# A change to a kernel

A Trainium2 kernel in raw Bass. Each change is traced through the code before it is run; then its result is given, and at the end why.

## The inputs

From the reference program:

~~~python
D_MODEL = 1024
BATCH = 1
SEQ = 1024
DEPTH = 1
N_FOX_HEADS = 8
FOX_HEAD_DIM = 64
FOX_WIDTH = N_FOX_HEADS * FOX_HEAD_DIM
N_DIFF_HEADS = 4
DIFF_QK_DIM = 64
DIFF_V_DIM = 2 * DIFF_QK_DIM
DIFF_QK_WIDTH = N_DIFF_HEADS * 2 * DIFF_QK_DIM
DIFF_WIDTH = N_DIFF_HEADS * DIFF_V_DIM
MIX_WIDTH = FOX_WIDTH + DIFF_WIDTH
IN_SIZES = (FOX_WIDTH, FOX_WIDTH, FOX_WIDTH, N_FOX_HEADS,
            DIFF_QK_WIDTH, DIFF_QK_WIDTH, DIFF_WIDTH)
IN_WIDTH = sum(IN_SIZES)
IN_SPLITS = tuple(int(v) for v in np.cumsum(IN_SIZES)[:-1])
ROPE_THETA = 500000.0
ROPE_DIM = DIFF_QK_DIM // 4
D_FF = 2816
FFN_RESIDUAL_WEIGHT = 0.5
Q_BLOCK = 128
RMS_EPS = 1e-6
DEPTH_2 = 2
CHUNK = 64
N_META = 16
EPS = 1e-6
N_EVEN = (DEPTH_2 + 1) // 2
N_ODD = DEPTH_2 // 2
CONV_W = 4
LRU_WIDTH = D_MODEL
LRU_BLOCKS = 4
LRU_BLOCK = LRU_WIDTH // LRU_BLOCKS
RG_LRU_C = 8.0
SSD_WIDTH = D_MODEL
SSD_HEAD_DIM = 64
SSD_HEADS = SSD_WIDTH // SSD_HEAD_DIM
SSD_GROUPS = 2
SSD_HPG = SSD_HEADS // SSD_GROUPS
def setup_inputs(seed=0):
    out = dict(first_inputs(seed))
    for name, value in second_inputs(seed + 1).items():
        if name != "x":
            out[name + "_2"] = value
    return out
def setup_inputs(seed=0):
    import zlib
    import numpy as np
    out = dict(_drawn_inputs(seed))
    spreads = {}
    factors = {'ffn1_post_g': 3.858,
     'mix_post_g': 3.456,
     'fox_forget_b': 8.0,
     'diff_lambda_q1': 8.0,
     'diff_subln_g': 4.391,
     'ffn2_pre_g': 5.502,
     'ffn2_post_g': 7.944,
     'lru_b_a_2': 8.0,
     'lru_b_x_2': 5.633,
     'ssd_d_2': 4.597,
     'ssd_norm_2': 2.852,
     'odd_norm_2': 3.24}
    for name, (base, spread) in spreads.items():
        noise = np.random.default_rng([zlib.crc32(name.encode()), seed]).standard_normal(out[name].shape)
        drawn = base * np.exp(spread * noise) if base else spread * noise
        out[name] = __import__('jax').numpy.asarray(drawn.astype(out[name].dtype))
    for name, factor in factors.items():
        out[name] = (out[name] * factor).astype(out[name].dtype)
    return out
~~~

## The kernel

This version passes the check below. Parts that the changes do not touch are left out, as marked.

~~~python
import itertools
import math
import concourse.bass as bass
from concourse import mybir
import numpy as np
D = 1024
T1 = 1024
META = 16
T2 = T1 + META
TK = 9 * 128
EPS = 1e-6
NEG = -1e30
HALVES = [(0, 512), (512, 1024)]
CHUNKS = [(0, 352), (352, 704), (704, 1040)]
# ... lines 15 to 56 left out
UNIT_AT = {name: n for n, name in enumerate(UNITS)}
# ... lines 58 to 62 left out
for _name, _w in [("ffn1_pre_g", 8), ("ffn1_post_g", 8), ("mix_pre_g", 8), ("mix_post_g", 8),
                  ("ffn2_pre_g", 8), ("ffn2_post_g", 8), ("even_norm_2", 8), ("odd_norm_2", 8),
                  ("final_norm_2", 8), ("lru_conv_w_2", 32), ("lru_conv_b_2", 8), ("lru_b_a_2", 8),
# ... lines 66 to 71 left out
MATS = ["ident", "ones", "rot"]
MATS2 = ["triu", "low", "ntri", "nones"]
class Sig:
    def __init__(self, handle, planned):
        self.h, self.planned, self.n, self.vals = handle, planned, 0, {}
    def up(self, key, by=1):
        self.n += by
        assert key not in self.vals
        self.vals[key] = self.n
        return self.h, by
    def val(self, key):
        return 1 if self.planned is None else self.planned[key]
class Sigs:
# ... lines 85 to 92 left out
    def up(self, name, key, by=1):
        return self[name].up(key, by)
# ... lines 95 to 102 left out
class Eng:
    def __init__(self, x, S, K):
        self.x, self.S, self.K = x, S, K
        self.seen, self.banks, self.held = {}, {}, {}
        self.nlate = self.nw = 0
    def wait_ge(self, name, key):
        sig = self.S[name]
        v = sig.val(key)
        if self.seen.get(name, 0) < v:
            self.seen[name] = v
            self.x.wait_ge(sig.h, v)
    def bank(self, b):
        for name, key in self.banks.get(b, ()):
            self.wait_ge(name, key)
class Buffers:
    def __init__(self, nc, ctx):
        self.nc = nc
        base = 16512
        at = self.at
# ... lines 122 to 142 left out
        f0 = o
        self.fxh, self.fxl = at("fxh", [8, T1], F32R, x0), at("fxl", [8, T1], F32R, x0 + 32768)
        self.rs1 = [at("rs1a", [256], F32, x0 + 65536), at("rs1b", [256], F32, f0 + 73728)]
        self.lam, self.lams = at("mlam", [256], F32, x0 + 65536), at("lams", [8], F32, f0 + 74752)
        self.acc = at("acc", [8, T1], F32, f0)
        self.hh, self.hl = at("hh", [4, T1], F32R, f0 + 32768), at("hl", [4, T1], F32R, f0 + 49152)
        self.t = [at(f"t{n}", [512], F32, f0 + off + 2048 * i)
                  for n, (off, i) in enumerate((off, i) for off in (65536, 57344, 40960) for i in range(4))]
        q0 = f0 + 32768
        self.ot = at("ot", [8, T1], F32, f0)
# ... lines 153 to 171 left out
        self.uh, self.ul = at("uh", [2, T2], F32R, f0), at("ul", [2, T2], F32R, f0 + 8320)
        self.yh, self.yl = at("yh", [2, T2], F32R, f0 + 16640), at("yl", [2, T2], F32R, f0 + 24960)
        self.lxin = [at("lxin0", [T2 + 8], F32, f0 + 33280), at("lxin1", [T2 + 8], F32, f0 + 70720)]
        self.lu = [at(f"lu{i}", [T2], F32, f0 + 37472 + 4160 * i) for i in range(2)]
        self.lb = [at(f"lb{i}", [T2], F32, f0 + 45792 + 4160 * i) for i in range(4)]
        self.lsm = at("lsm", [64], F32, f0 + 62432)
        self.lz = [at(f"lz{i}", [352], F32, f0 + 62688 + 1408 * i) for i in range(2)]
        self.lg = at("lg", [T2], F32, f0 + 66560)
        self.ldec, self.ltmp = at("ldec", [16], F32, f0 + 74784), at("ltmp", [64], F32, f0 + 47104)
# ... lines 181 to 188 stand in the diff
        self.sdt = at("sdt", [9, 16], F32, f0 + 62720)
        self.sxin = [at("sxin0", [T2 + 8], F32, f0 + 63296), at("sxin1", [T2 + 8], F32, r0)]
        self.scv = [at("scv0", [T2], F32, f0 + 67488), at("scv1", [T2], F32, r0 + 4192)]
        self.sz = [at(f"sz{i}", [352], F32, r0 + 8352 + 1408 * i) for i in range(2)]
        self.szin = [at(f"szin{i}", [T2], F32, f0 + 4160 * i) for i in range(8)]
        p = x0
# ... lines 195 to 216 left out
        many = iter(range(f0 + 33280, f0 + 33280 + 29 * 1408, 1408))
# ... lines 218 to 223 left out
        self.oot = at("oot", [8, T2], F32, f0)
        p = f0 + 33280
# ... lines 226 to 248 left out
    def at(self, name, shape, dt, off):
        return self.nc.alloc_sbuf_tensor_at(name, [128] + shape, dt, offset=off)
    def v(self, name, i=0):
        c = VEC[name] + i
        return self.vec[:, c:c + 1]
    def m(self, name):
        if name in MATS2:
            i = MATS2.index(name)
            return self.mat2[:, i * 128:(i + 1) * 128]
        i = MATS.index(name)
        return self.mat[:, i * 128:(i + 1) * 128]
    def bank(self, b, n=512, p0=0, p1=128):
        return self.ps[p0:p1, b * 512:b * 512 + n]
# ... lines 262 to 270 left out
    S, K = sp.S, sp.K
# ... lines 272 to 279 left out
    S, K = act.S, act.K
# ... lines 281 to 287 left out
def pool_units(pool, i):
    S, K = pool.S, pool.K
    while pool.nw <= min(i, NUNITS - 1):
        n = pool.nw
        pool.wait_ge("w_hi", n)
        pool.x.tensor_tensor(K.wlo[n % 3][:, :], K.raw[n % 2][:, :], K.whi[n % 3][:, :],
                             ALU.subtract).then_inc(*S.up("w_lo", n))
        pool.nw += 1
# ... lines 296 to 304 left out
def pe_product(pe, out, K, part, key, wait=None):
    S = pe.S
    for k in range(K):
# ... lines 308 to 313 left out
        if k == K - 1:
            last.then_inc(*S.up("pe_group", key))
# ... lines 316 to 320 left out
def dve_rsqrt(dve, K, tag, st, p, n, dim, factor):
    S = dve.S
    R, V = K.t[2 + 2 * p][:, 0:n], K.t[5][:, 0:n]
# ... lines 324 to 334 left out
class Late:
    def __init__(self, tag, c, pre, banks, dest, post=None, factor=1.0, ready=None, gates=(), xfree=(), back=None,
                 destfree=(), second=False):
# ... lines 338 to 340 left out
        self.second = second
        if second:
            c0, c1 = self.cols = CHUNKS[c]
# ... lines 344 to 362 left out
def even_tiles(K, c):
    return [(K.lr[c], 0, CHUNKS[c][1] - CHUNKS[c][0])]
def even_norms():
    return [Late("n4", c, "even_norm_2", (c, (5, 7, 0)[c]), even_tiles, "ffn2_post_g", 0.5,
                 lambda k, c=c: ("dve_acc", (2, 10, k, min(c, 1))), [("pe_group", ("d", 2, 9, 7, 1))],
                 [("pe_group", ("u", 2, 21, 1))],
                 destfree=[("pool_ffn", (2, 21, 1)), ("dve_ffn", ("us", 2, 21, 1))], second=True) for c in range(3)]
def norm_tiles(K, L, st):
    c0, c1 = L.cols if st else L.acols
    V, R = (K.lv[L.c], K.ly[L.c]) if L.second else (K.t[5 + 2 * L.c], K.t[4 + 2 * L.c])
    return V[:, 0:c1 - c0], R[:, 0:c1 - c0]
def rows_of(K, L, k):
    c0, c1 = L.cols
    return K.res[:, k, c0:c1] if L.second else K.res[:, k, META + c0:META + c1]
def high_of(K, L, k):
    c0, c1 = L.cols
    return (K.xh if L.second else K.fxh)[:, k, c0:c1]
# ... lines 380 to 385 stand in the diff
    else:
        e.wait_ge("late_y", (L.tag, k))
def act_square(act, L, st, k):
    S, K = act.S, act.K
    q = act.nlate
    act.nlate += 1
    if st:
        rows_ready(act, L, k)
        src = rows_of(K, L, k)
    else:
        act.wait_ge(*L.ready(k))
        src = K.acc[:, k, L.acols[0]:L.acols[1]]
    n = L.cols[1] - L.cols[0] if st else L.acols[1] - L.acols[0]
    if k == 0:
        for g in L.gates:
# ... lines 401 to 407 stand in the diff
    pe.nlate += 1
    b = L.banks[st]
    n = L.cols[1] - L.cols[0] if st else L.acols[1] - L.acols[0]
# ... lines 411 to 417 stand in the diff
        pe.banks[b] = [("late_root", (L.tag, st, "v"))]
def dve_variance(dve, L, st):
    S, K = dve.S, dve.K
    V, R = norm_tiles(K, L, st)
    dve.wait_ge("pe_late", (L.tag, st))
    if st and L.post is not None:
# ... lines 424 to 426 left out
def act_root(act, L, st):
    S, K = act.S, act.K
    V, R = norm_tiles(K, L, st)
# ... lines 430 to 435 left out
def dve_root(dve, L, st):
    S, K = dve.S, dve.K
    V, R = norm_tiles(K, L, st)
# ... lines 439 to 450 left out
    for i, (tile, o, n) in enumerate(pieces):
        key = (L.tag, 1, "r") if i == len(pieces) - 1 else (L.tag, 1, "r", i)
        dve.x.scalar_tensor_tensor(tile[:, 0:n], V[:, o:o + n], 1.5, R[:, o:o + n], ALU.add,
                                   ALU.mult).then_inc(*S.up("late_root", key))
def dve_apply(dve, L, k):
    S, K = dve.S, dve.K
    c0, c1 = L.acols
# ... lines 458 to 466 left out
    S, K = act.S, act.K
# ... lines 468 to 473 left out
    S, K = dve.S, dve.K
# ... lines 475 to 484 left out
    for L in norms:
# ... lines 486 to 489 left out
def pe_ffn(pe, f, norms, after):
    S, K = pe.S, pe.K
# ... lines 492 to 494 left out
        for c, (c0, c1) in enumerate(HALVES):
# ... lines 496 to 505 left out
        S.freed[ig] = "pe_group", ("g", f, j, 1)
        S.freed[iu] = "pe_group", ("u", f, j, 1)
    def down_group(b, c, ft, wh, wl):
        nonlocal nb
        c0, c1 = HALVES[c]
        pb = 4 + nb % 4
        nb += 1
        def part(k):
            o = k * 512 + ft % 4 * 128
            s = (2 * b + k) % 4
            return wh[:, o:o + 128], wl[:, o:o + 128], K.hh[:, s, c0:c1], K.hl[:, s, c0:c1]
# ... lines 517 to 521 left out
    def down(b):
        for h in range(2):
            i, wh, wl = pe_unit(pe, f"D{f}.{b}.{h}")
            for fi in range(4):
                for c in range(2):
                    down_group(b, c, 4 * h + fi, wh, wl)
# ... lines 528 to 544 left out
def ffn_places(e, f, gate_up, down_group, units, after):
# ... lines 546 to 550 left out
    for b in range(11):
        at_gate_up(2 * b)
        if b:
            for h in range(2):
                units(e, UNIT_AT[f"D{f}.{b - 1}.{h}"] + 1)
                for fi in range(4):
                    for c in range(2):
                        down_group(b - 1, c, 4 * h + fi)
# ... lines 559 to 568 left out
def act_ffn(act, f, norms, after):
    S, K = act.S, act.K
    def gate_up(j, c):
        c0, c1 = HALVES[c]
# ... lines 573 to 581 left out
        act.x.activation(K.hh[:, s, c0:c1], eb, ACT.Copy).then_inc(*S.up("act_ffn", ("hh", f, j, c)))
    ffn_places(act, f, gate_up, lambda b, c, ft: None, act_units, after)
def dve_ffn(dve, f, norms, after):
    S, K = dve.S, dve.K
    nb = 0
    def scaled(out, b, c, what, j):
        pieces = side_tiles(K, c)
        for i, (tile, o, n) in enumerate(pieces):
            key = (what, f, j, c) if i == len(pieces) - 1 else (what, f, j, c, i)
            dve.x.tensor_tensor(out[:, o:o + n], K.bank(b)[:, o:o + n], tile[:, 0:n],
                                ALU.mult).then_inc(*S.up("dve_ffn", key))
# ... lines 593 to 609 left out
        c0, c1 = HALVES[c]
# ... lines 611 to 614 left out
            dve.x.tensor_copy(acc, pp).then_inc(*S.up("dve_acc", (f, b, ft, c)))
        else:
            dve.x.tensor_tensor(acc, acc, pp, ALU.add).then_inc(*S.up("dve_acc", (f, b, ft, c)))
    ffn_places(dve, f, gate_up, down_group, lambda e, i: None, after)
def pool_ffn(pool, f, norms, after):
    S, K = pool.S, pool.K
    def gate_up(j, c):
        c0, c1 = HALVES[c]
        s = j % 4
        pool.wait_ge("act_ffn", ("hh", f, j, c))
        if j == 2 and c == 0:
            late_done(pool, norms)
        pool.x.tensor_tensor(K.hl[:, s, c0:c1], K.t[2 * c + 1][:, :], K.hh[:, s, c0:c1],
                             ALU.subtract).then_inc(*S.up("pool_ffn", (f, j, c)))
    ffn_places(pool, f, gate_up, lambda b, c, ft: None, pool_units, after)
def act_in(act, norms):
    S, K = act.S, act.K
    act_units(act, UNIT_AT["U1.0"])
    act.wait_ge("dve_lru", "e1")
    act.x.activation(K.ltmp[:, 8:16], K.ltmp[:, 8:16], ACT.Exp).then_inc(*S.up("act_lru", "e1"))
    for L in norms:
# ... lines 636 to 644 left out
    for L in norms:
# ... lines 646 to 727 left out
class IntoMixerPool:
# ... lines 729 to 734 left out
    def end(self):
        pool_units(self.pool, UNIT_AT["IN.24"] + 2)
# ... lines 737 to 785 left out
class IntoEvenDve:
# ... lines 787 to 795 left out
    def end(self):
# ... lines 797 to 819 left out
        K = dve.K
        dve.wait_ge("dve_lru", "n8")
        dve.x.tensor_copy(K.lsm[:, 32:48], K.ldec[:, :]).then_inc(*dve.S.up("dve_lru", "decay"))
        dve_first(dve, 0)
        for k in range(8):
            dve_apply(dve, d, k)
            if k:
# ... lines 827 to 836 stand in the diff
    def __init__(self, pool, norms):
        self.pool, self.norms = pool, norms
    def begin(self):
        pass
    def beside(self, ft):
        pass
    def end(self):
        pool, K = self.pool, self.pool.K
        pool_units(pool, UNIT_AT["E.8"])
        pool.wait_ge("pe_group", ("d", 2, 10, 7, 1))
        pool.wait_ge("dve_ffn", ("mul", 2, 21, 1))
        for ti in range(2):
            pool.x.memset(K.lxin[ti][:, 0:3], 0.0).then_inc(*pool.S.up("pool_lru", ("zero", ti)))
# ... lines 850 to 1028 left out
def pe_mixer(pe, norms, after):
    S, K = pe.S, pe.K
    PS = K.ps
    def gate(c):
        c0, c1 = HALVES[c]
# ... lines 1034 to 1038 left out
        S.freed[i] = "pe_group", ("gate", c)
    def project(t):
        for w, (which, u) in enumerate(MIX_PROJ):
# ... lines 1042 to 1059 left out
        c0, c1 = HALVES[0]
# ... lines 1061 to 1152 left out
            last = pe.x.matmul(PS[64 * i:64 * i + 64, 2560:3072], K.m("ones")[:, 0:64], sum_tile(K, t, c)[:, i, :])
# ... lines 1154 to 1170 left out
        c0, c1 = HALVES[c]
# ... lines 1172 to 1178 left out
    def var(t, c, r):
        pe.bank(2 * r)
        pe.wait_ge("act_mix", ("square", t, c))
        pe.x.matmul(K.bank(2 * r), K.m("ones"), K.mb[:, 0, :]).then_inc(*S.up("pe_mix", ("var", t, c)))
# ... lines 1183 to 1218 left out
    c0, c1 = HALVES[1]
# ... lines 1220 to 1226 left out
        S.freed[i] = "pe_group", ("out", f, 1)
        pe_out_step(pe, after, f)
    pe_out_end(pe, after)
def act_mixer(act, norms, after):
    S, K = act.S, act.K
    PS = K.ps
    late_done(act, norms)
    def project(t):
        for w, (which, u) in enumerate(MIX_PROJ):
# ... lines 1236 to 1295 left out
    def square(t, c):
        c0, c1 = HALVES[c]
        act.wait_ge("dve_mix", ("sum", t, c))
        act.x.activation(K.mb[:, 0, :], K.ot[:, t, c0:c1], ACT.Square).then_inc(*S.up("act_mix", ("square", t, c)))
    def var(t, c, r):
        R, V = K.mb[:, 0, :], K.mb[:, 1, :]
# ... lines 1302 to 1306 left out
        (c0, c1), (k0, k1) = HALVES[c], PARTS[p]
# ... lines 1308 to 1355 left out
def dve_mixer(dve, norms, after):
    S, K = dve.S, dve.K
    PS = K.ps
# ... lines 1359 to 1364 left out
    dve.x.tensor_scalar(K.mones[:, :], K.m("ones"), -1.0, None, ALU.mult).then_inc(*S.up("dve_mix", "ones"))
    for c, (c0, c1) in enumerate(HALVES):
# ... lines 1367 to 1374 left out
        for w, (which, u) in enumerate(MIX_PROJ):
# ... lines 1376 to 1396 left out
        c0, c1 = HALVES[0]
# ... lines 1398 to 1414 left out
        c0, c1 = HALVES[c]
# ... lines 1416 to 1422 left out
        c0, c1 = HALVES[c]
# ... lines 1424 to 1433 left out
        c0, c1 = HALVES[c]
# ... lines 1435 to 1446 left out
    def root(t, c):
        c0, c1 = HALVES[c]
        o = K.ot[:, t, c0:c1]
        R, V = K.mb[:, 0, :], K.mb[:, 1, :]
# ... lines 1451 to 1496 left out
    c0, c1 = HALVES[1]
# ... lines 1498 to 1502 left out
def pool_mixer(pool, A, norms):
    S, K = pool.S, pool.K
    pool.wait_ge("ld_meta", 0)
    for c, (c0, c1) in enumerate(((0, META + 512), (META + 512, T2))):
# ... lines 1507 to 1509 left out
    def project(t):
        for w, (which, u) in enumerate(MIX_PROJ):
            pool_units(pool, UNIT_AT[mixer_unit(t, u)] + 1)
            for c in range(2):
# ... lines 1514 to 1517 left out
                if c:
                    pool_units(pool, UNIT_AT[mixer_unit(t, u)] + 2)
                yield
    def rows():
        for f in range(8):
            pool_units(pool, UNIT_AT[f"OUT.{f}"] + 1)
# ... lines 1524 to 1547 left out
        c0, c1 = HALVES[c]
# ... lines 1549 to 1557 left out
        (c0, c1), (k0, k1) = HALVES[c], PARTS[p]
# ... lines 1559 to 1590 left out
    for f in range(8):
        pool_units(pool, UNIT_AT[f"OUT.{f}'"] + 1)
    pool_units(pool, UNIT_AT["OUT.7'"] + 2)
def even_places(e, first, conv_in, conv, out_rows, gate, recur, z_unit, finish=lambda g, tj: None):
    for g in range(4):
        if g:
            for ti in range(2):
                if (g, ti) != (1, 1):
                    conv_in(g, ti)
                conv(g, ti)
            gate(g, 0)
            for hh in range(2):
                out_rows(g - 1, hh)
# ... lines 1604 to 1610 left out
        finish(g, 1)
    z_unit(0)
    z_unit(1)
    for hh in range(2):
        out_rows(3, hh)
FIRST = ("E.0", "E.1", "E.8")
FIRST_BANK = {"E.0": (0, 1, 2), "E.1": (3, 4, 3), "E.8": (6, 5, 7)}
# ... lines 1618 to 1628 stand in the diff
    for c, (c0, c1) in enumerate(CHUNKS):
        b = banks[c]
        pe.bank(b)
        pe_product(pe, K.bank(b, c1 - c0), 8, eight(K, wh, wl, c0, c1), (name, c))
        pe.banks[b] = [freed(c)]
    S.freed[i] = "pe_group", (name, 2)
def gate_free(g, tj):
    if tj:
        return [("dve_conv", (2 * g, 3))]
    return [("dve_lru", ("gate", g - 1, 0))] if g else []
def pe_even(pe, norms):
    S, K = pe.S, pe.K
    def first():
        freed = {"E.0": lambda c: ("dve_lru", ("xin", 0, c)), "E.1": lambda c: ("dve_lru", ("xin", 1, c)),
                 "E.8": lambda c: ("dve_lru", ("silu", 0, 0, c))}
        for c, (c0, c1) in enumerate(CHUNKS):
            for name in FIRST:
                i, wh, wl = pe_unit(pe, name)
                b = FIRST_BANK[name][c]
# ... lines 1648 to 1658 left out
    def conv_in(g, ti):
        tile = 2 * g + ti
        pe_unit3(pe, f"E.{tile}", conv_banks(ti), lambda c: ("dve_lru", ("xin", tile, c)))
    def gate(g, tj):
        pe_unit3(pe, f"E.{8 + 2 * g + tj}", gate_banks(g, tj), lambda c: ("dve_lru", ("silu", g, tj, c)))
    def recur(g, tj):
# ... lines 1665 to 1669 left out
        for which in range(2):
            for c, (c0, c1) in enumerate(CHUNKS):
# ... lines 1672 to 1676 left out
                pe_product(pe, K.bank(b, c1 - c0), 2, part, ("L", g, tj, which, c))
                pe.banks[b] = [("act_lru", ("sig", g, tj, which, c))]
        if tj:
            S.freed[i] = "pe_group", ("L", g, 1, 1, 2)
    def out_rows(g, hh):
        i, wh, wl = pe_unit(pe, f"EO.{g}.{hh}")
        for tj in range(2):
# ... lines 1684 to 1690 stand in the diff
                pe.bank(b)
                pe_product(pe, K.bank(b, c1 - c0), 2, part, ("EO", g, 4 * hh + fi, c))
                pe.banks[b] = [("dve_rows", (g, 4 * hh + fi, c))]
        S.freed[i] = "pe_group", ("EO", g, 4 * hh + 3, 2)
    def z_unit(k):
        pe_unit3(pe, f"E.{16 + k}", conv_banks(k), lambda c: ("dve_z", (k, c)))
    even_places(pe, first, conv_in, lambda g, ti: None, out_rows, gate, recur, z_unit)
def act_even(act, norms):
    S, K = act.S, act.K
# ... lines 1700 to 1702 left out
    def sigmoid(g, tj, c):
        c0, c1 = CHUNKS[c]
        act.wait_ge("dve_lru", ("gs", g, tj, c))
        act.x.activation(K.bank(gate_banks(g, tj)[c], c1 - c0), gate_tile(K, tj)[:, c0:c1],
                         ACT.Sigmoid).then_inc(*S.up("act_lru", ("sg", g, tj, c)))
    def first():
# ... lines 1709 to 1712 left out
        conv(0, 0)
        act_units(act, UNIT_AT["L.0"])
        conv(0, 1)
# ... lines 1716 to 1720 left out
    def conv(g, ti):
        tile = 2 * g + ti
        act.wait_ge("dve_conv", (tile, 3))
        if g:
            act.wait_ge("pe_group", ("L", g - 1, 1, 1, 2))
        act.x.activation(K.uh[:, ti, :], K.lu[ti][:, :], ACT.Copy).then_inc(*S.up("act_lru", ("uh", g, ti)))
# ... lines 1727 to 1732 left out
    def recur(g, tj):
        tile = 2 * g + tj
        act_units(act, UNIT_AT[f"L.{g}"] + 1)
        for which, dst, bname in ((0, R_, "lru_b_a_2"), (1, I_, "lru_b_x_2")):
            if (g, tj) != (0, 0):
                pg, pt = (g, 0) if tj else (g - 1, 1)
                act.wait_ge("dve_lru", ("ir" if which == 0 else "scan", pg, pt))
            for c, (c0, c1) in enumerate(CHUNKS):
# ... lines 1741 to 1745 left out
        act.wait_ge("dve_lru", "decay")
# ... lines 1747 to 1753 left out
        act.wait_ge("dve_lru", ("clip", g, tj))
# ... lines 1755 to 1758 left out
        act.wait_ge("dve_lru", ("half", g, tj))
        act.x.activation(R_, R_, ACT.Exp, scale=0.5).then_inc(*S.up("act_lru", ("mult", g, tj)))
    def finish(g, tj):
        act.wait_ge("dve_lru", ("gate", g, tj))
# ... lines 1763 to 1765 left out
    def out_rows(g, hh):
        act_units(act, UNIT_AT[f"EO.{g}.{hh}"] + 1)
        act_units(act, UNIT_AT[f"EO.{g}.{hh}"] + 2)
    def z_unit(k):
        nonlocal nz
        act_units(act, UNIT_AT[f"E.{16 + k}"] + 1)
        for c, (c0, c1) in enumerate(CHUNKS):
            z = K.lzs[nz % 2][:, 0:c1 - c0]
            act.wait_ge("dve_z", (k, c))
            act.x.activation(z, z, ACT.Silu).then_inc(*S.up("act_z", (k, c)))
            nz += 1
        act_units(act, UNIT_AT[f"E.{16 + k}"] + 2)
# ... lines 1778 to 1783 stand in the diff
                        ALU.add).then_inc(*S.up("dve_conv", (key, 0)))
    for k in range(1, 4):
        dve.wait_ge("dve_conv", (key, k - 1))
        dve.x.scalar_tensor_tensor(out, x[:, k:k + T2], K.v(wname, nw * k + tile), out, ALU.mult,
                                   ALU.add).then_inc(*S.up("dve_conv", (key, k)))
class Decay:
    def __init__(self, dve):
        self.dve, self.S, self.n = dve, dve.S, 0
        K = dve.K
        self.L, self.E1, self.Z, self.Z2 = [K.ltmp[:, 8 * i:8 * i + 8] for i in range(4)]
        self.AC, self.N8 = K.ldec[:, 0:8], K.ldec[:, 8:16]
        self.lam = K.vec[:, VEC["lru_lambda_2"]:VEC["lru_lambda_2"] + 8]
    def step(self, i):
        self.n += 1
        i.then_inc(*self.S.up("dve_lru", ("decay", self.n)))
        self.dve.wait_ge("dve_lru", ("decay", self.n))
    def begin(self):
        dve, step, S, L, E1, Z, Z2, AC = self.dve, self.step, self.S, self.L, self.E1, self.Z, self.Z2, self.AC
        step(dve.x.tensor_scalar(L, self.lam, -1.0, None, ALU.mult))
        dve.x.tensor_tensor(E1, L, self.lam, ALU.min).then_inc(*S.up("dve_lru", "e1"))
# ... lines 1804 to 1809 left out
    def end(self):
        dve, step, S, L, Z, Z2, AC = self.dve, self.step, self.S, self.L, self.Z, self.Z2, self.AC
# ... lines 1812 to 1817 left out
        dve.x.tensor_scalar(self.N8, AC, -1.0, None, ALU.mult).then_inc(*S.up("dve_lru", "n8"))
def dve_xin(dve, g, ti, c, b):
    S, K = dve.S, dve.K
    tile = 2 * g + ti
    c0, c1 = CHUNKS[c]
    dve.wait_ge("pe_group", (f"E.{tile}", c))
    if g:
        dve.wait_ge("dve_conv", (tile - 2, 3))
        if ti == 0:
            dve.wait_ge("dve_lru", ("gate", g - 1, 1))
    dve.x.tensor_tensor(K.lxin[ti][:, 3 + c0:3 + c1], K.bank(b, c1 - c0), K.lr[c][:, 0:c1 - c0],
                        ALU.mult).then_inc(*S.up("dve_lru", ("xin", tile, c)))
def dve_gate(dve, g, tj, c):
    S, K = dve.S, dve.K
    c0, c1 = CHUNKS[c]
# ... lines 1833 to 1835 left out
    dve.x.tensor_tensor(gate_tile(K, tj)[:, c0:c1], K.bank(gate_banks(g, tj)[c], c1 - c0), K.lr[c][:, 0:c1 - c0],
                        ALU.mult).then_inc(*S.up("dve_lru", ("gs", g, tj, c)))
# ... lines 1838 to 1841 left out
def dve_first(dve, c):
    dve_first_root(dve, c)
    for ti in range(2):
        dve_xin(dve, 0, ti, c, FIRST_BANK[f"E.{ti}"][c])
    dve_gate(dve, 0, 0, c)
def dve_even(dve, norms):
    S, K = dve.S, dve.K
    R_, I_, A_, L_ = (t[:, :] for t in K.lb)
    nz = 0
    def silu(g, tj, c):
        G = gate_tile(K, tj)
        c0, c1 = CHUNKS[c]
        dve.wait_ge("act_lru", ("sg", g, tj, c))
        dve.x.tensor_tensor(G[:, c0:c1], K.bank(gate_banks(g, tj)[c], c1 - c0), G[:, c0:c1],
                            ALU.mult).then_inc(*S.up("dve_lru", ("silu", g, tj, c)))
    def first():
# ... lines 1858 to 1868 stand in the diff
        for c in range(3):
            dve_xin(dve, g, ti, c, conv_banks(ti)[c])
    def conv(g, ti):
        tile = 2 * g + ti
        for c in range(3):
            dve.wait_ge("dve_lru", ("xin", tile, c))
        if g:
            dve.wait_ge("pool_lru", ("iu", g - 1, ti))
            dve.wait_ge("pool_lru", ("ul", g - 1, ti))
        dve_conv4(dve, K.lu[ti][:, :], K.lxin[ti], "lru_conv_w_2", 8, "lru_conv_b_2", tile, tile)
# ... lines 1879 to 1883 left out
    def recur(g, tj):
        dve.wait_ge("act_lru", ("tanh", g, tj))
        dve.x.tensor_scalar(L_, L_, 1e-18, None, ALU.max).then_inc(*S.up("dve_lru", ("clip", g, tj)))
        dve.wait_ge("act_lru", ("ln1", g, tj))
        dve.x.tensor_tensor(R_, R_, L_, ALU.subtract).then_inc(*S.up("dve_lru", ("half", g, tj)))
        dve.wait_ge("pool_lru", ("iu", g, tj))
        dve.wait_ge("act_lru", ("mult", g, tj))
        dve.x.tensor_tensor(I_, I_, R_, ALU.mult).then_inc(*S.up("dve_lru", ("ir", g, tj)))
        dve.wait_ge("dve_lru", ("ir", g, tj))
        dve.x.tensor_tensor_scan(L_, A_, I_, 0.0, ALU.mult, ALU.add).then_inc(*S.up("dve_lru", ("scan", g, tj)))
        dve.wait_ge("dve_lru", ("scan", g, tj))
        dve.x.tensor_tensor(L_, L_, gate_tile(K, tj), ALU.mult).then_inc(*S.up("dve_lru", ("gate", g, tj)))
# ... lines 1896 to 1902 stand in the diff
    def z_unit(k):
        nonlocal nz
        for c, (c0, c1) in enumerate(CHUNKS):
            if nz >= 2:
                dve.wait_ge(f"st_z{nz % 2}", nz - 2)
            dve.wait_ge("pe_group", (f"E.{16 + k}", c))
            dve.x.tensor_tensor(K.lzs[nz % 2][:, 0:c1 - c0], K.bank(conv_banks(k)[c], c1 - c0), K.lr[c][:, 0:c1 - c0],
                                ALU.mult).then_inc(*S.up("dve_z", (k, c)))
            nz += 1
    even_places(dve, first, conv_in, conv, out_rows, gate, recur, z_unit)
def pool_even(pool, A, norms):
    S, K = pool.S, pool.K
    nz = 0
    def first():
        late_done(pool, norms)
        pool_units(pool, UNIT_AT["E.3"])
        conv(0, 0)
        pool_units(pool, UNIT_AT["L.0"])
        conv(0, 1)
    def conv_in(g, ti):
        pool_units(pool, UNIT_AT[f"E.{2 * g + ti}"] + 1)
        pool_units(pool, UNIT_AT[f"E.{2 * g + ti}"] + 2)
    def conv(g, ti):
        pool.wait_ge("act_lru", ("uh", g, ti))
        pool.x.tensor_tensor(K.ul[:, ti, :], K.lu[ti][:, :], K.uh[:, ti, :],
                             ALU.subtract).then_inc(*S.up("pool_lru", ("ul", g, ti)))
    def gate(g, tj):
        pool_units(pool, UNIT_AT[f"E.{8 + 2 * g + tj}"] + 1)
        if not tj:
            pool_units(pool, UNIT_AT[f"L.{g}"] + 1)
    def recur(g, tj):
        pool_units(pool, UNIT_AT[f"L.{g}"] + 1)
        if tj:
            pool_units(pool, UNIT_AT[f"L.{g}"] + 3)
# ... lines 1937 to 1942 stand in the diff
    def out_rows(g, hh):
        pool_units(pool, UNIT_AT[f"EO.{g}.{hh}"] + 1)
        pool_units(pool, UNIT_AT[f"EO.{g}.{hh}"] + 2)
    def z_unit(k):
        nonlocal nz
        pool_units(pool, UNIT_AT[f"E.{16 + k}"] + 1)
        for c, (c0, c1) in enumerate(CHUNKS):
# ... lines 1950 to 1952 left out
        pool_units(pool, UNIT_AT[f"E.{16 + k}"] + 2)
    even_places(pool, first, conv_in, conv, out_rows, gate, recur, z_unit)
# ... lines 1955 to 1964 left out
def pe_ssd_in(pe):
    S, K = pe.S, pe.K
    PS = K.ps
    held = []
    def flush():
        k = held.pop(0)
        src = K.scv[k % 2] if k < 8 else None
        pe.wait_ge("act_ssd", ("silu", k))
        for part in range(3):
# ... lines 1974 to 1976 left out
            for j, (t0, n) in enumerate(bs):
                s_ = src[:, t0:t0 + n] if k < 8 else K.sbc[:, k - 8, t0:t0 + n]
# ... lines 1979 to 1981 left out
    for k in range(12):
        pe_unit3(pe, f"E.{24 + k}", (0, 1, 2), lambda c: ("dve_ssd", ("xin", k, c)))
# ... lines 1984 to 2001 left out
def act_ssd_in(act):
    S, K = act.S, act.K
    nz = 6
    for k in range(12):
# ... lines 2006 to 2011 left out
        act.wait_ge("dve_conv", (("s", k), 3))
        act.x.activation(C_ if k < 8 else K.sbc[:, k - 8, :], C_, ACT.Silu).then_inc(*S.up("act_ssd", ("silu", k)))
        if k in Z_AT:
            z = Z_AT[k]
            act_units(act, UNIT_AT[f"E.{16 + z}"] + 1)
            for c, (c0, c1) in enumerate(CHUNKS):
# ... lines 2018 to 2035 left out
def dve_ssd_in(dve):
    S, K = dve.S, dve.K
    PS = K.ps
# ... lines 2039 to 2050 left out
    for k in range(12):
# ... lines 2052 to 2060 left out
        if k >= 2:
            dve.wait_ge("dve_conv", (("s", k - 2), 3))
        for c, (c0, c1) in enumerate(CHUNKS):
            dve.wait_ge("pe_group", (f"E.{24 + k}", c))
            dve.x.tensor_tensor(X_[:, 3 + c0:3 + c1], K.bank(c, c1 - c0), K.sr[c][:, 0:c1 - c0],
                                ALU.mult).then_inc(*S.up("dve_ssd", ("xin", k, c)))
        dve.wait_ge("dve_ssd", ("xin", k, 2))
# ... lines 2068 to 2072 left out
        if k in Z_AT:
            z = Z_AT[k]
            for c, (c0, c1) in enumerate(CHUNKS):
# ... lines 2076 to 2087 left out
    for c, (c0, c1) in enumerate(CHUNKS):
# ... lines 2089 to 2129 left out
def pool_ssd_in(pool, A):
    S, K = pool.S, pool.K
# ... lines 2132 to 2139 left out
    for k in range(12):
        pool_units(pool, UNIT_AT[f"E.{24 + k}"] + 1)
        pool_units(pool, UNIT_AT[f"E.{24 + k}"] + 2)
        if k in Z_AT:
            z = Z_AT[k]
            pool_units(pool, UNIT_AT[f"E.{16 + z}"] + 1)
            for c, (c0, c1) in enumerate(CHUNKS):
# ... lines 2147 to 2150 left out
            pool_units(pool, UNIT_AT[f"E.{16 + z}"] + 2)
    pool_units(pool, UNIT_AT["E.36"] + 1)
    pool_units(pool, UNIT_AT["E.36"] + 2)
    pool.wait_ge("dve_ssd", ("dt", 2))
    pool.x.dma_start(K.mat2[:, :], A["mat2"]).then_inc(*S.up("ld_mat2", 0, 16))
    pool_units(pool, UNIT_AT["EB.2"])
SCAN = [(c, g) for c in range(9) for g in range(2)]
def scan_places(front, load, turn, back):
    late, prev = [], None
    for item in SCAN + [None]:
        if item:
            front(*item)
            if item[1] and item[0]:
                load(item[0] - 1)
# ... lines 2165 to 2170 left out
        prev = item
    turn(late.pop(0))
def pe_scan(pe):
    S, K = pe.S, pe.K
    PS = K.ps
# ... lines 2176 to 2180 left out
    pe.x.matmul(PS[:, 288:432], K.m("ones"), K.sad[:, :]).then_inc(*S.up("pe_ssd", "ex"))
# ... lines 2182 to 2234 left out
def act_scan(act):
    S, K = act.S, act.K
    PS = K.ps
# ... lines 2238 to 2248 left out
    def turn(c):
# ... lines 2250 to 2252 left out
        for half in range(2):
            b = 6 + half
            src = r3(PS[:, b * 512:b * 512 + 512], 4)[:, :, 0:n]
            act.wait_ge("pe_ssd", ("turn", c, half))
            act.x.activation(K.res[:, 4 * half:4 * half + 4, t0:t0 + n], src,
                             ACT.Copy).then_inc(*S.up("act_ssd", ("turn", c, half)))
    scan_places(front, lambda k: None, turn, lambda c, g: None)
def dve_scan(dve):
    S, K = dve.S, dve.K
    PS = K.ps
# ... lines 2263 to 2309 left out
    S, K = pool.S, pool.K
# ... lines 2311 to 2336 left out
    S, K = sp.S, sp.K
# ... lines 2338 to 2351 left out
EB_AT = {item: n for n, item in enumerate(EB_ORDER)}
# ... lines 2353 to 2355 left out
Q_SUMS = {(1, 0): [(2, k) for k in (5, 6, 7)]}
ODD_SUMS = [x for place in EB_SUMS.values() for x in place] + Q_SUMS[1, 0]
ODD_SUM_AT = {item: n for n, item in enumerate(ODD_SUMS)}
def columns(c):
    c0, c1 = CHUNKS[c]
# ... lines 2361 to 2370 left out
def pe_even_out(pe):
    S, K = pe.S, pe.K
    scan_end(pe)
    def gated_sum(c, k):
# ... lines 2375 to 2378 left out
        pe.x.matmul(K.bank(6 + grp, columns(c)[2]), K.m("ones"), gated_square(K, c, k), start=k % 4 == 0,
# ... lines 2380 to 2387 left out
    for f, c in EB_ORDER:
        c0, c1, w = columns(c)
        i, wh, wl = pe_unit(pe, f"EB.{f}")
        part = eight(K, wh, wl, c0, c1)
        wait = paced(c) if f == 0 else None
# ... lines 2393 to 2402 left out
        for item in EB_SUMS.get((f, c), ()):
            pe_odd_sum(pe, *item)
def pe_odd_sum(pe, c, k):
    S, K = pe.S, pe.K
# ... lines 2407 to 2410 left out
    pe.x.matmul(K.bank(b, columns(c)[2]), K.m("ones"), odd_square(K, c, k), start=k == 0, stop=k == 7,
                skip_group_check=True).then_inc(*S.up("pe_odd_sum", (c, k)))
    pe.banks[b] = [("odd_root", (c, "v"))]
def act_root_of(act, name, tag, R, V):
    S = act.S
    act.wait_ge(f"{name}_root", (*tag, "v"))
    act.x.activation(R, V, ACT.Ln).then_inc(*S.up(f"{name}_rs", (*tag, "ln")))
    act.wait_ge(f"{name}_rs", (*tag, "ln"))
    act.x.activation(R, R, ACT.Exp, scale=-0.5).then_inc(*S.up(f"{name}_rs", tag))
def dve_root_of(dve, name, tag, R, V):
    S = dve.S
# ... lines 2422 to 2430 left out
def odd_tiles(K, c):
    w = columns(c)[2]
    return K.nr[c][:, 0:w], K.gv[c % 2][:, 0:w]
def act_even_out(act):
    S, K = act.S, act.K
    scan_end(act)
    exp_ln(act)
    def operand(c, k):
        c0, c1, w = columns(c)
# ... lines 2440 to 2445 left out
        act.x.activation(gated_square(K, c, k), y, ACT.Square).then_inc(*S.up("gated_sq", (c, k)))
    def root(c, grp):
        act_root_of(act, "gated", (c, grp), *gated_tiles(K, c, grp))
# ... lines 2449 to 2457 left out
    for item in EB_SUMS[5, 0] + EB_SUMS[7, 0] + EB_SUMS[6, 1]:
        act_odd_square(act, *item)
    act_root_of(act, "odd", (0,), *odd_tiles(K, 0))
    for item in EB_SUMS[7, 1]:
        act_odd_square(act, *item)
    for k in range(8):
        act_odd_high(act, 0, k)
    act_units(act, UNIT_AT["Q.24"])
    for item in EB_SUMS[6, 2]:
# ... lines 2467 to 2478 stand in the diff
    n = ODD_SUM_AT[c, k]
    act.wait_ge("dve_eb", ("add", k, c))
    if n >= SQUARES:
        act.wait_ge("pe_odd_sum", ODD_SUMS[n - SQUARES])
    else:
        act.wait_ge("pe_gated", (2, 7))
    act.x.activation(odd_square(K, c, k), K.res[:, k, c0:c1], ACT.Square).then_inc(*S.up("odd_sq", (c, k)))
def act_odd_high(act, c, k):
    S, K = act.S, act.K
    c0, c1, w = columns(c)
# ... lines 2489 to 2491 left out
def dve_even_out(dve):
    S, K = dve.S, dve.K
    scan_end(dve)
    def gate(c, k):
        c0, c1, w = columns(c)
# ... lines 2497 to 2500 left out
        c0, c1, w = columns(c)
# ... lines 2502 to 2527 left out
        c0, c1, w = columns(c)
# ... lines 2529 to 2532 left out
    def odd_variance(c):
        dve.wait_ge("pe_odd_sum", (c, 7))
        if c == 2:
            dve.wait_ge("odd_root", (0, "r"))
        elif c < 2:
            dve.wait_ge("gated_root", (2, c, "r"))
        dve.x.tensor_scalar(odd_tiles(K, c)[1], K.bank(6 + c % 2, columns(c)[2]), 1.0 / D, EPS, ALU.mult,
                            ALU.add).then_inc(*S.up("odd_root", (c, "v")))
    def apply(c, k):
        c0, c1, w = columns(c)
# ... lines 2543 to 2545 left out
        dve.x.scalar_tensor_tensor(K.et[4 + k % 4][:, 0:w], K.res[:, k, c0:c1], K.v("odd_norm_2", k), odd_tiles(K, c)[0],
                                   ALU.mult, ALU.mult).then_inc(*S.up("odd_y", (c, k)))
    def odd_low(c, k):
        c0, c1, w = columns(c)
# ... lines 2550 to 2555 left out
    def odd_norm(c, between):
        dve_root_of(dve, "odd", (c,), *odd_tiles(K, c))
        for k in range(8):
            apply(c, k)
            if k:
                odd_low(c, k - 1)
            if k in between:
                between[k]()
        odd_low(c, 7)
# ... lines 2565 to 2585 left out
        for f in range(3):
            add(f, c)
    for f, c in EB_ORDER[9:19]:
        both(f, c)
    odd_variance(0)
    both(6, 1)
    odd_norm(0, {3: lambda: both(7, 1), 7: lambda: both(5, 2)})
# ... lines 2593 to 2600 stand in the diff
    for c, (c0, c1) in enumerate(CHUNKS):
        pool.wait_ge("gated_lo", (c, 7))
        pool.wait_ge("gated_sq", (c, 7))
        pool.x.dma_start(K.res[:, :, c0:c1], A["rs"][:, :, c0:c1]).then_inc(*S.up(f"back_e{c}", 0, 16))
    pool_units(pool, UNIT_AT["Q.26"])
def _odd_items():
    out = []
    for t in range(8):
        for ci in range(3):
            top = (CHUNKS[ci][1] - 1) // 128
# ... lines 2611 to 2616 left out
def odd_geometry(it):
    n, t, ci, kb, top = it
    c0, c1 = CHUNKS[ci]
# ... lines 2620 to 2678 left out
def odd_gates(e):
    e.wait_ge("spill", "odd")
# ... lines 2681 to 2687 left out
def pe_odd(pe):
    S, K = pe.S, pe.K
    PS = K.ps
    for c, (c0, c1) in enumerate(CHUNKS):
        for k in range(3):
# ... lines 2693 to 2700 left out
            for item in Q_SUMS.get((k, c), ()):
                pe_odd_sum(pe, *item)
    for k in range(3, 8):
        pe_unit3(pe, f"Q.{24 + k}", range(3 * (k % 2), 3 * (k % 2) + 3), lambda c: ("act_odd", ("g", k, c)))
    def project(t):
        for which, w in ODD_PROJ:
            i, wh, wl = pe_unit(pe, f"Q.{8 * w + t}")
            for c, (c0, c1) in enumerate(CHUNKS):
# ... lines 2709 to 2718 left out
                last.then_inc(*S.up("pe_prj", ("odd", t, which, c)))
                pe.banks[b] = [("act_prj" if which == "v" else "dve_prj", ("odd", t, which, c))]
                yield
            S.freed[i] = "pe_prj", ("odd", t, which, 2)
    def turn(t, part):
# ... lines 2724 to 2726 left out
        pe.wait_ge("act_prj", ("odd", t, "v", 2))
# ... lines 2728 to 2732 left out
    def rows():
        c0, c1 = CHUNKS[0]
# ... lines 2735 to 2750 left out
    def z(it):
        n, t, ci, kb, top = it
        c0, c1, s0, x0, x1 = odd_geometry(it)
# ... lines 2754 to 2756 left out
        pe.wait_ge("dve_prj", ("odd", t, "k", 2))
        pe.wait_ge("dve_prj", ("odd", t, "q", ci))
# ... lines 2759 to 2773 left out
        c0, c1, s0, x0, x1 = odd_geometry(it)
# ... lines 2775 to 2796 left out
        c0, c1, s0, x0, x1 = odd_geometry(it)
# ... lines 2798 to 2827 left out
def act_odd(act):
    S, K = act.S, act.K
    def silu(k, c):
        c0, c1 = CHUNKS[c]
# ... lines 2832 to 2849 left out
    def project(t):
        for which, w in ODD_PROJ:
# ... lines 2852 to 2854 left out
            for c, (c0, c1) in enumerate(CHUNKS):
# ... lines 2856 to 2858 left out
                act.wait_ge("pe_prj", ("odd", t, which, c))
# ... lines 2860 to 2867 left out
                act.x.activation(dst[:, c0:c1], K.bank(odd_bank(t, w, c), c1 - c0), ACT.Copy,
                                 scale=scale).then_inc(*S.up("act_prj", ("odd", t, which, c)))
# ... lines 2870 to 2877 left out
        c0, c1, s0, x0, x1 = odd_geometry(it)
# ... lines 2879 to 2885 left out
        c0, c1, s0, x0, x1 = odd_geometry(it)
# ... lines 2887 to 2893 left out
        c0, c1, s0, x0, x1 = odd_geometry(it)
# ... lines 2895 to 2897 left out
    def part(c, p):
        (c0, c1), (k0, k1) = CHUNKS[c], PARTS[p]
        act.wait_ge("dve_odd", ("o", chunk_last(k1 - 1, c)))
        act.wait_ge("pe_prj", ("odd", 7, "q", 2))
# ... lines 2902 to 2920 left out
def dve_odd(dve):
    S, K = dve.S, dve.K
    PS = K.ps
# ... lines 2924 to 2930 left out
    def project(t):
        for which, w in ODD_PROJ:
            hi, lo = {"q": (K.oqh, K.oql), "k": (K.okh[t % 2], K.okl[t % 2]), "v": (None, None)}[which]
            for c, (c0, c1) in enumerate(CHUNKS):
                for k in range(7):
                    yield
                if which != "v":
                    dve.wait_ge("act_prj", ("odd", t, which, c))
                    dve.x.scalar_tensor_tensor(lo[:, c0:c1], K.bank(odd_bank(t, w, c), c1 - c0), 0.125 if which == "q" else 1.0,
                                               hi[:, c0:c1], ALU.mult,
                                               ALU.subtract).then_inc(*S.up("dve_prj", ("odd", t, which, c)))
# ... lines 2942 to 2957 left out
        c0, c1, s0, x0, x1 = odd_geometry(it)
# ... lines 2959 to 2966 left out
        c0, c1, s0, x0, x1 = odd_geometry(it)
# ... lines 2968 to 2973 left out
        c0, c1, s0, x0, x1 = odd_geometry(it)
# ... lines 2975 to 2979 left out
        c0, c1, s0, x0, x1 = odd_geometry(it)
# ... lines 2981 to 2986 left out
        c0, c1 = CHUNKS[ci]
# ... lines 2988 to 3016 left out
def pool_odd(pool, A):
    S, K = pool.S, pool.K
    for k in range(8):
# ... lines 3020 to 3023 left out
        if k == 0:
            for c in range(3):
                pool.wait_ge("odd_lo", (c, 7))
            pool.x.dma_start(A["rs"], K.res[:, :, :]).then_inc(*S.up("spill", "odd", 16))
# ... lines 3028 to 3035 left out
        for which, w in ODD_PROJ:
# ... lines 3037 to 3046 left out
        c0, c1, s0, x0, x1 = odd_geometry(it)
# ... lines 3048 to 3051 left out
        (c0, c1), (k0, k1) = CHUNKS[c], PARTS[p]
# ... lines 3053 to 3056 left out
        c0, c1 = CHUNKS[c]
# ... lines 3058 to 3109 left out
    S, K = dve.S, dve.K
    c0, c1 = CHUNKS[c]
# ... lines 3112 to 3116 left out
    S, K = pe.S, pe.K
# ... lines 3118 to 3141 left out
def act_final(act):
    S, K = act.S, act.K
    odd_end(act)
    for what, arg in LAST:
# ... lines 3146 to 3148 left out
        elif what == "square":
# ... lines 3150 to 3156 left out
            act.x.activation(last_square(K, ci, k, c1 - c0), K.oot[:, k, c0:c1],
                             ACT.Square).then_inc(*S.up("act_last", (ci, k)))
        elif what == "root":
            c0, c1 = CUTS[arg]
            R = K.t[2 + 2 * (arg % 2)][:, 0:c1 - c0]
# ... lines 3162 to 3166 left out
def dve_final(dve):
    S, K = dve.S, dve.K
    odd_end(dve)
    for what, arg in LAST:
# ... lines 3171 to 3177 left out
        elif what == "apply":
# ... lines 3179 to 3181 left out
            R = K.t[2 + 2 * (ci % 2)][:, 0:c1 - c0]
# ... lines 3183 to 3191 left out
    S, K = sp.S, sp.K
    for ci, (c0, c1) in enumerate(CUTS):
# ... lines 3194 to 3214 left out
    S, K = act.S, act.K
# ... lines 3216 to 3219 left out
    for c, (c0, c1) in enumerate(HALVES):
# ... lines 3221 to 3240 left out
def dve_program(dve):
    S, K = dve.S, dve.K
# ... lines 3243 to 3246 left out
    for n, (out, src) in enumerate(((K.idb, K.m("ident")), (K.cmb, K.t[0][:, 0:128]), (K.smb, K.t[0][:, 128:256]))):
        dve.x.tensor_copy(out[:, :], src).then_inc(*S.up("dve_const", n))
# ... lines 3249 to 3270 left out
    S, K = pool.S, pool.K
    norms = in_norms(), mix_norms(), out_norms(), even_norms()
    for c, (c0, c1) in enumerate(HALVES):
# ... lines 3274 to 3291 left out
        K = Buffers(nc, ctx)
# ... lines 3293 to 3298 left out
        S = Sigs(lambda name: ctx.enter_context(nc.semaphore(name)), plan)
# ... lines 3300 to 3316 left out
    K, N = w.shape
# ... lines 3318 to 3338 left out
    put("E", _tiles(w))
# ... lines 3340 to 3393 left out
    I = {k: np.asarray(a) for k, a in inputs.items()}
# ... lines 3395 to 3419 left out
~~~

## The check

Each version is built for the chip and then run in the instruction-level simulator with its race detector on. The run must end, and the outputs must be finite and agree with the reference within bounds. A version can fail by a data race, a semaphore race, a deadlock, NaN or inf, wrong values, a read of memory that it has not written, or a refusal by the build. The simulator fills memory that was never written with NaN and refuses most reads of bytes that still belong to an earlier tile. The race detector takes semaphore waits and drains, with what follows from them, as order. Queue order serves between TensorE's matmuls and transposes, except in the row-tile case below; on another engine it does not order a compute instruction's write after an earlier compute instruction's read, whatever the distance. It also counts as data races, when nothing orders them, two engines on one PSUM bank and 32-partition quadrant, reads included; two matmuls from different row tiles of one tiling mode into one bank and quadrant; and two Pool instructions in which different Q7 cores both read or both write the same 16 partitions, the cores being counted from each operand's start partition. A wait on an engine's compute instruction covers its earlier compute instructions. Most reads of SBUF or PSUM bytes last written under another tensor's name are refused, padding included.

## Change 1, to the kernel above

~~~diff
--- before.py
+++ after.py
@@ -181,8 +181,9 @@
         self.lzs = [at(f"lzs{i}", [352], F32, f0 + 1408 * i) for i in range(2)]
         self.lr = [self.rs0] + self.lz
         self.sr = [self.rs0, at("sr1", [352], F32, f0 + 71648), at("sr2", [352], F32, f0 + 73056)]
-        self.lv = [self.t[5], at("lv1", [512], F32, f0 + 49152), at("lv2", [512], F32, f0 + 53248)]
-        self.ly = [self.t[4], at("ly1", [512], F32, f0 + 51200), at("ly2", [512], F32, f0 + 55296)]
+        self.lq = [at(f"lq{i}", [352], F32, f0 + 45792 + 1408 * i) for i in range(3)]
+        self.lv = [self.t[5], at("lv1", [352], F32, f0 + 50016), at("lv2", [352], F32, f0 + 51424)]
+        self.ly = [self.t[4], at("ly1", [352], F32, f0 + 52832), at("ly2", [352], F32, f0 + 54240)]
         self.sx = at("sx", [9, 1024], F32, f0)
         self.sbc = at("sbc", [4, T2], F32, f0 + 36864)
         self.sbt = at("sbt", [9, 256], F32, f0 + 53504)
@@ -380,6 +381,8 @@
 def low_of(K, L, k):
     c0, c1 = L.cols
     return (K.xl if L.second else K.fxl)[:, k, c0:c1]
+def square_tile(K, L, q):
+    return K.lq[q % 3] if L.second else K.t[8 + q % 3]
 def rows_ready(e, L, k):
     if L.post is None:
         e.wait_ge(f"ld_x{L.c}{k // 2}", 0)
@@ -401,7 +404,7 @@
             act.wait_ge(*g)
     if q >= 3:
         act.wait_ge("pe_late", q - 3)
-    act.x.activation(K.t[8 + q % 3][:, 0:n], src, ACT.Square).then_inc(*S.up("late_sq", q))
+    act.x.activation(square_tile(K, L, q)[:, 0:n], src, ACT.Square).then_inc(*S.up("late_sq", q))
 def pe_square(pe, L, st, k):
     S, K = pe.S, pe.K
     q = pe.nlate
@@ -411,7 +414,7 @@
     pe.wait_ge("late_sq", q)
     if k == 0:
         pe.bank(b)
-    pe.x.matmul(K.bank(b, n), K.m("ones"), K.t[8 + q % 3][:, 0:n], start=k == 0, stop=k == 7,
+    pe.x.matmul(K.bank(b, n), K.m("ones"), square_tile(K, L, q)[:, 0:n], start=k == 0, stop=k == 7,
                 skip_group_check=True).then_inc(*S.up("pe_late", q))
     if k == 7:
         S["pe_late"].vals[(L.tag, st)] = S["pe_late"].n
@@ -827,10 +830,13 @@
                 dve_low(dve, d, k - 1)
             if k == 2:
                 dve_variance(dve, b, 1)
+            if k in (1, 3):
+                dve_conv_rows(dve, k // 2, 0)
             if k == 4:
                 dve_root(dve, b, 1)
         dve_low(dve, d, 7)
         dve_first(dve, 1)
+        dve_conv_rows(dve, 0, 1)
         dve_variance(dve, d, 1)
         dve_root(dve, d, 1)
 class IntoEvenPool:
@@ -1618,11 +1624,11 @@
 def gate_banks(g, tj):
     if tj:
         return 6, 7, 2
-    return (FIRST_BANK["E.8"], (0, 1, 2), (3, 4, 5), (3, 4, 5))[g]
+    return (3, 4, 5) if g else FIRST_BANK["E.8"]
 def conv_banks(ti):
     return (0, 1, 2) if ti else (3, 4, 5)
-def rows_bank(hh, fi, c):
-    return (0, 1, 2, 6, 7)[(12 * hh + 3 * fi + c + 1) % 5]
+def rows_bank(g, hh, fi, c):
+    return ((3, 4, 5, 6, 7) if g == 3 else (0, 1, 2, 6, 7))[(12 * hh + 3 * fi + c + 1) % 5]
 def pe_unit3(pe, name, banks, freed):
     S, K = pe.S, pe.K
     i, wh, wl = pe_unit(pe, name)
@@ -1684,7 +1690,7 @@
             pe.wait_ge("pool_lru", ("yl", g, tj))
         for fi in range(4):
             for c, (c0, c1) in enumerate(CHUNKS):
-                b = rows_bank(hh, fi, c)
+                b = rows_bank(g, hh, fi, c)
                 def part(k):
                     o = k * 512 + fi * 128
                     return wh[:, o:o + 128], wl[:, o:o + 128], K.yh[:, k, c0:c1], K.yl[:, k, c0:c1]
@@ -1778,6 +1784,19 @@
     even_places(act, first, conv_in, conv, out_rows, gate, recur, z_unit, finish)
 def gate_tile(K, tj):
     return K.lxin[0][:, 3:3 + T2] if tj else K.lg[:, :]
+def dve_conv_rows(dve, tile, c):
+    S, K = dve.S, dve.K
+    c0, c1 = CHUNKS[c]
+    x, out = K.lxin[tile], K.lu[tile][:, c0:c1]
+    def key(k):
+        return (tile, k) if c == 2 else (tile, k, c)
+    dve.wait_ge("dve_lru", ("xin", tile, c))
+    dve.x.tensor_scalar(out, x[:, c0:c1], K.v("lru_conv_w_2", tile), K.v("lru_conv_b_2", tile), ALU.mult,
+                        ALU.add).then_inc(*S.up("dve_conv", key(0)))
+    for k in range(1, 4):
+        dve.wait_ge("dve_conv", key(k - 1))
+        dve.x.scalar_tensor_tensor(out, x[:, c0 + k:c1 + k], K.v("lru_conv_w_2", 8 * k + tile), out, ALU.mult,
+                                   ALU.add).then_inc(*S.up("dve_conv", key(k)))
 def dve_conv4(dve, out, x, wname, nw, bname, tile, key):
     S, K = dve.S, dve.K
     dve.x.tensor_scalar(out, x[:, 0:T2], K.v(wname, tile), K.v(bname, tile), ALU.mult,
@@ -1858,11 +1877,12 @@
         late_done(dve, norms)
         dve_first_root(dve, 2)
         dve_xin(dve, 0, 0, 2, FIRST_BANK["E.0"][2])
-        conv(0, 0)
+        dve_conv_rows(dve, 0, 2)
+        dve_conv_rows(dve, 1, 1)
+        dve_xin(dve, 0, 1, 2, FIRST_BANK["E.1"][2])
+        dve_conv_rows(dve, 1, 2)
         silu(0, 0, 0)
         silu(0, 0, 1)
-        dve_xin(dve, 0, 1, 2, FIRST_BANK["E.1"][2])
-        conv(0, 1)
         dve_gate(dve, 0, 0, 2)
         silu(0, 0, 2)
     def conv_in(g, ti):
@@ -1896,7 +1916,7 @@
     def out_rows(g, hh):
         for fi in range(4):
             for c, (c0, c1) in enumerate(CHUNKS):
-                b = rows_bank(hh, fi, c)
+                b = rows_bank(g, hh, fi, c)
                 r = K.res[:, 4 * hh + fi, c0:c1]
                 dve.wait_ge("pe_group", ("EO", g, 4 * hh + fi, c))
                 dve.x.tensor_tensor(r, r, K.bank(b, c1 - c0), ALU.add).then_inc(*S.up("dve_rows", (g, 4 * hh + fi, c)))
@@ -1937,6 +1957,8 @@
         I_ = K.lb[1][:, :]
         pool.wait_ge("act_lru", ("sig", g, tj, 1, 2))
         pool.x.tensor_tensor(I_, I_, K.lu[tj][:, :], ALU.mult).then_inc(*S.up("pool_lru", ("iu", g, tj)))
+        if not tj:
+            pool_units(pool, UNIT_AT[f"L.{g}"] + 2)
         pool.wait_ge("act_lru", ("yh", g, tj))
         pool.x.tensor_tensor(K.yl[:, tj, :], K.lb[3][:, :], K.yh[:, tj, :],
                              ALU.subtract).then_inc(*S.up("pool_lru", ("yl", g, tj)))
@@ -2467,12 +2489,13 @@
         act_odd_square(act, *item)
     act_units(act, UNIT_AT["Q.25"])
     act_root_of(act, "odd", (1,), *odd_tiles(K, 1))
+    for item in Q_SUMS[1, 0]:
+        act_odd_square(act, *item)
     act_units(act, UNIT_AT["Q.26"])
     for k in range(8):
         act_odd_high(act, 1, k)
-    for item in Q_SUMS[1, 0]:
-        act_odd_square(act, *item)
-    act_root_of(act, "odd", (2,), *odd_tiles(K, 2))
+        if k == 5:
+            act_root_of(act, "odd", (2,), *odd_tiles(K, 2))
 def act_odd_square(act, c, k):
     S, K = act.S, act.K
     c0, c1, w = columns(c)
@@ -2593,8 +2616,7 @@
     both(6, 2)
     odd_variance(1)
     both(7, 2)
-    odd_norm(1, {})
-    odd_variance(2)
+    odd_norm(1, {5: lambda: odd_variance(2)})
     odd_norm(2, {})
 def pool_even_out(pool, A):
     S, K = pool.S, pool.K
~~~

### Trace

1. The hunks in order.
- Buffers: new `lq0..2` (1408 B each) at f0+45792; `lv1`, `lv2`, `ly1`, `ly2` shrink to 352 columns and move to f0+50016..55648.
- `square_tile`: picks `K.lq[q % 3]` for `L.second`, else `K.t[8 + q % 3]`.
- `act_square`, `pe_square`: write and read `square_tile`; semaphores `late_sq`, `pe_late` unchanged.
- `IntoEvenDve.end`: chunk 0 convolutions of tiles 0 and 1 at k = 1, 3; chunk 1 of tile 0 after `dve_first(dve, 1)`.
- `gate_banks`: g = 1 goes from banks (0,1,2) to (3,4,5). `rows_bank`: g = 3 uses (3,4,5,6,7).
- PE `out_rows`: passes g.
- `dve_conv_rows`: new; reads `lxin[tile]`, writes `lu[tile]`, increments `dve_conv`.
- `dve_even.first`: the remaining chunk convolutions replace `conv(0, 0)`, `conv(0, 1)`.
- DVE `out_rows`: passes g.
- Pool `recur`: an extra `pool_units` for tj = 0.
- `act_even_out`: `Q_SUMS[1, 0]` squares earlier, root of chunk 2 at k = 5.
- `dve_even_out`: `odd_variance(2)` at k = 5 of `odd_norm(1)`.

2. Byte map, offsets from f0. `lq`: 45792..47200, 47200..48608, 48608..50016. `lv1` 50016, `lv2` 51424, `ly1` 52832, `ly2` 54240..55648. The new tiles do not overlap each other. `norm_tiles` slices at most 352 columns (CHUNKS widths 352, 352, 336; `acols` is set in left-out lines), which fits. `lu0` covers 37472..41632 and `lu1` 41632..45792; `t[8..10]` cover 40960..47104, so the move to `lq` clears the squares off `lu`, which is now written earlier. The older tenants of 45792..55648 include `hh` (32768..49152), `hl` (49152..65536), `t10`, `t11`, `ltmp` (47104..47360) and `lb0..2`.

3. `lq` against the FFN. Does a square land on `hh` or `hl` while TensorE still reads it? `hh` slot s covers 32768+4096s: slot 2 is 40960..45056, slot 3 is 45056..49152. `hl` slot 0 is 49152..53248, slot 1 53248..57344. With `s = (2 * b + k) % 4`, block 9 uses slots 2, 3 and block 10 uses slots 0, 1, taking two k per block as 22 gate units over 11 blocks give. The even norms' gate is `("pe_group", ("d", 2, 9, 7, 1))`: it frees slots 2, 3, which is where the old `t[8..10]` lay. `lq0`, `lq1` lie inside `hh` slot 3. `lq2` runs 48608..50016, so its last 864 bytes (columns 136..351) fall in `hl` slot 0, columns 0..215, which block 10 reads for half c = 0.

4. What orders those squares after block 10? A stage 0 square k does `act.wait_ge(*L.ready(k))` with `("dve_acc", (2, 10, k, min(c, 1)))`. That increment belongs to the accumulate of PSUM group (10, c, ft = k), so it covers block 10's groups up to ft = k only (the DVE wait itself is in left-out lines). For chunk 0, three consecutive q among k = 0..2 include one with `q % 3 == 2`. That square writes `lq2` knowing only groups ft ≤ 2. Groups ft = 3..7, c = 0 still read `K.hl[:, 0, 0:512]` afterwards. The other wait, `pe_late` q−3, covers TensorE only up to that sum matmul, whose position among the down groups is left out. The per-k `ready` key and a gate at block 9 rather than 10 show the squares are placed beside block 10; `IntoEvenPool.end` has its own later wait on `("d", 2, 10, 7, 1)`. So ScalarE writes bytes under the name `lq2` between TensorE reads of them as `hl`. No printed wait closes this. If the write is followed by the read, either the race detector reports it or the read is refused as another tensor's bytes.

5. `lq` against `ltmp`. 47104..47360 straddles `lq0` and `lq1`, and lay in `t11` and `hh` slot 3. `Decay` keeps its result in `ldec` at 74784 and the later copy reads `K.ldec`; since `hh` overwrites `ltmp` in every FFN, it is dead by then.

6. `dve_conv_rows`, data. Chunk c reads `x[:, c0:c1 + 3]`; `dve_xin` writes `3 + c0:3 + c1`. Chunk 0 reads 0..355 and xin wrote 3..355; chunk 1 reads 352..707, with 352..355 from chunk 0; chunk 2 reads 704..1043 of 1048. `wait_ge("dve_lru", ("xin", tile, c))` covers the earlier DVE writes. Each tap waits on `key(k - 1)`. Weight indices `8 * k + tile` match `nw * k + tile`. Keys `(tile, k)` are issued once, for c = 2, and `act`'s wait on `(tile, 3)` covers chunks 0 and 1 of the same engine. All six chunks appear: (0,0), (1,0), (0,1), (0,2), (1,1), (1,2).

7. The padding columns 0..3. Pool writes them: `memset(K.lxin[ti][:, 0:3], 0.0)` with key `("zero", ti)`. No printed line waits on that key; the printed `conv` does not either, so the wait sits in left-out lines (827–836 region, `dve_first_root` or `late_done`). If it is `late_done`, at the top of `first`, the chunk 0 convolutions now precede it and race with the memset. This is open on the printed lines, and would come after step 4.

8. Early writes of `lu`. They follow xin of `E.0`, whose TensorE group is issued after the FFN, so `hh` slots 1..3 are read out. `t[8..10]` are no longer used by the second norms. The `lv`/`ly` bytes were `hl` slots 0, 1 before as well, so their waits still apply to the same region. `lb0` over `lq` is first written in `recur`, after `late_done` and the L products.

9. PSUM banks. g = 1 gate on (3,4,5): `conv_in(1, 0)` left `pe.banks[b]` at the xin keys and `pe.bank(b)` waits on them, as for g = 2, 3 on the same banks. g = 3 rows on 3..7: banks 3..5 carry `("dve_z", (0, c))`, and `pe.bank(b)` precedes each product; PE and DVE call the same `rows_bank`. Index for hh = 0, fi = 0, c = 0 is 1, bank 4; last trip (12+9+2+1) % 5 = 4, bank 7. What `pe_ssd_in` finds on 0..2 is `dve_z` of unit 1, waited by `pe_unit3`.

10. Pool's extra `pool_units(L.g + 2)` waits on `w_hi`, before `yl`. Whether ScalarE issues that unit before it needs `yl` depends on the left-out `UNITS` order; a deadlock here cannot be shown.

11. Odd tail. ACT squares (2,5..7) wait on `dve_eb` adds, the last from `both(7, 2)`, issued before `odd_norm(1)`. DVE `odd_variance(2)` waits on `pe_odd_sum (2, 7)`, issued by TensorE at k = 1, c = 0 of `pe_odd`, needing units `Q.24`, `Q.25`, already issued by ACT. ACT's root at k = 5 waits on `(2, "v")`, which DVE issues after `odd_low(1, 4)`, needing highs up to 4. No cycle on the printed lines. V of chunk 2 is `gv[0]`, guarded by `("odd_root", (0, "r"))`; R is `nr[2]`.

12. Weighing. First in program order is the overlap of `lq2` with `hl` slot 0 during block 10 of the second FFN, guarded only by the block 9 gate and a per-k wait. It should show as an unordered ScalarE write against TensorE reads; a refusal of the `hl` read as foreign bytes is the close alternative. The padding memset of step 7 is a later, possible race. The forecast is a data race.

Verdict before the run: it fails with a data race (chance of passing: 10 in 100).

### Result

The version failed with a data race.

~~~text
RaceCondition: Single-core race (core 0)
WRITE(lq2_142) without proper synchronization with prior op READ(hl_75) which is PE instruction #9573, but this WRITE is only synchronized with PE instructions through #9558.
Prior Instruction I-11081 :  PE Matmult out=[dt.float32@ps_set+3584:[[4096, 128], [1, 512]]] in=[dt.float32r@hl_75_set:[[4096, 128], [1, 512]], dt.float32r@whi0_58_set+384:[[1024, 128], [1, 128]]] start_tensor_calc=False stop_tensor_calc=False tile_size=(128, 128) tile_position=(0, 0) 
Current Instruction I-24334 : ACT Activation wait:S[dve_acc]>=337 out=[dt.float32@lq2_142_set:[[352, 128], [1, 336]]] in=[dt.float32@acc_73_set:[[8192, 128], [1, 336]], 0, 1, 0] func=ActivationFunctionType.Square  update:S[late_sq]++1
~~~

## Why change 1 failed

Another version passed the same check. Against the failing version:

~~~diff
--- before.py
+++ after.py
@@ -181,7 +181,7 @@
         self.lzs = [at(f"lzs{i}", [352], F32, f0 + 1408 * i) for i in range(2)]
         self.lr = [self.rs0] + self.lz
         self.sr = [self.rs0, at("sr1", [352], F32, f0 + 71648), at("sr2", [352], F32, f0 + 73056)]
-        self.lq = [at(f"lq{i}", [352], F32, f0 + 45792 + 1408 * i) for i in range(3)]
+        self.lq = [at(f"lq{i}", [352], F32, f0 + o) for i, o in enumerate((45792, 47200, 60800))]
         self.lv = [self.t[5], at("lv1", [352], F32, f0 + 50016), at("lv2", [352], F32, f0 + 51424)]
         self.ly = [self.t[4], at("ly1", [352], F32, f0 + 52832), at("ly2", [352], F32, f0 + 54240)]
         self.sx = at("sx", [9, 1024], F32, f0)
~~~

The cause is `self.lq = [at(f"lq{i}", [352], F32, f0 + 45792 + 1408 * i) ...]`. It puts `lq2` at f0+48608..50016, while `hl` starts at f0+49152, so 864 bytes of `lq2` alias `hl` slot 0, columns 0..215.

With `s = (2 * b + k) % 4`, block 10 reads slots 0 and 1. The even norms' gate `("pe_group", ("d", 2, 9, 7, 1))` frees only slots 2 and 3. The Square I-24334 waits on `dve_acc` for its own k, which orders it after PE #9558 only; the Matmult I-11081 (#9573) reads `hl` slot 0, columns 0..511, unordered with it. It comes after the block 10 group that this wait covers, and its weight offset +384 gives k = 0 and `ft % 4 = 3`: a later block 10 group.

The deciding rule is the checker's, reported in the message: one engine's write must be ordered after another engine's earlier read by a wait. In the passing kernel the squares went to `t[8..10]` (40960..47104), inside `hh` slots 2 and 3, which that gate protects.

The repair moves `lq2` to f0+60800..62208, inside `hl` slots 2 and 3 (57344..65536), which the block 9 gate covers: a cure.

A chip would be harmed too (not run): the Trainium skill, "Trainium Architecture — The Big Picture", says engines synchronize only through semaphores, so squares can replace `hl` values TensorE still multiplies.

The trace in hindsight. Steps 3 and 4 decided it: the byte map, the 864-byte overlap and the block 9 gate all recount correctly. One detail of step 7 is false: lines 827–836 are not left out; they stand in the diff and hold no wait on the `"zero"` key. Step 4 guessed a chunk 0 square with k ≤ 2 and rested on left-out lines for the sums' placement; the message bears the guess out: the Square reads 336 columns of `acc` with no offset, that is k = 0 from column 0, the chunk 0 square. The result settles race against refusal of foreign bytes. Step 7's possible memset race rested on left-out waits: the passing version keeps those convolutions and raises none. It likewise shows no deadlock for steps 10 and 11 in the simulator.

To carry over. When scratch tiles are moved to hand-placed offsets over a slotted buffer, compute each tile's end byte and check that every slot it touches is freed by the wait that guards its first write.
